# A change to a kernel

A Trainium2 kernel in Tile. Each change is traced through the code before it is run; then its result is given, and at the end why.

## The inputs

From the reference program:

~~~python
D_MODEL = 2048
BATCH = 1
SEQ = 256
DEPTH = 2
DEC_BATCH = 8
DEC_SEQ = 8
PAST_LEN = 1024
PAGE_SIZE = 128
N_META = 16
N_MIXERS = 2
N_HGRN_LAYERS = (DEPTH + 1) // 2
N_SWA_LAYERS = DEPTH // 2
HGRN_EXPAND = 128
HGRN_WIDTH = D_MODEL
HGRN_HEADS = HGRN_WIDTH // HGRN_EXPAND
HGRN_DK = HGRN_EXPAND
HGRN_DV = HGRN_WIDTH // HGRN_HEADS
HGRN_CHUNK = 64
SWA_HEAD_DIM = 64
SWA_Q_HEADS = D_MODEL // SWA_HEAD_DIM
SWA_KV_HEADS = SWA_Q_HEADS // 8
SWA_GROUP = SWA_Q_HEADS // SWA_KV_HEADS
SWA_WIDTH = SWA_Q_HEADS * SWA_HEAD_DIM
SWA_KV_WIDTH = SWA_KV_HEADS * SWA_HEAD_DIM
SWA_SCALE = SWA_HEAD_DIM ** -0.5
WINDOW = 128
SWA_BLOCK = 128
DEEPNORM_ALPHA = (2.0 * DEPTH) ** 0.25
DEEPNORM_BETA = (8.0 * DEPTH) ** -0.25
LN_EPS = 1e-5
RMS_EPS = 1e-6
kernel_name = 'hybrid_hgrn2_swa_sink_deepnorm_step'
_drawn_inputs = setup_inputs
def setup_inputs(seed: int = 0) -> dict:
    key = jax.random.key(seed)
    ks = jax.random.split(key, 16)
    nrm = jax.random.normal
    f32 = jnp.float32
    swa_in_width = 2 * SWA_WIDTH + 2 * SWA_KV_WIDTH
    return {
        'x_prompt': nrm(ks[0], (BATCH, SEQ, D_MODEL), f32),
        'x_sample': nrm(ks[1], (DEC_BATCH, DEC_SEQ, D_MODEL), f32),
        'state_hgrn': 0.5 * nrm(ks[2], (N_HGRN_LAYERS, DEC_BATCH, HGRN_HEADS, HGRN_DK, HGRN_DV), f32),
        'cache_swa_k': nrm(ks[3], (N_SWA_LAYERS, DEC_BATCH, WINDOW, SWA_KV_HEADS, SWA_HEAD_DIM), f32),
        'cache_swa_v': nrm(ks[4], (N_SWA_LAYERS, DEC_BATCH, WINDOW, SWA_KV_HEADS, SWA_HEAD_DIM), f32),
        'meta_tokens': nrm(ks[5], (N_META, D_MODEL), f32),
        'hgrn_w_in': nrm(ks[6], (N_HGRN_LAYERS, D_MODEL, 4 * HGRN_WIDTH), f32) * D_MODEL ** -0.5,
        'hgrn_lb_logits': 0.1 * nrm(ks[7], (DEPTH + 1, HGRN_WIDTH), f32),
        'hgrn_norm_w': 1.0 + 0.02 * nrm(ks[8], (N_HGRN_LAYERS, HGRN_HEADS, HGRN_DV), f32),
        'hgrn_w_out': nrm(ks[9], (N_HGRN_LAYERS, HGRN_WIDTH, D_MODEL), f32) * (HGRN_WIDTH ** -0.5 * DEEPNORM_BETA),
        'swa_w_in': nrm(ks[10], (N_SWA_LAYERS, D_MODEL, swa_in_width), f32) * D_MODEL ** -0.5,
        'swa_sinks': 0.5 * nrm(ks[11], (N_SWA_LAYERS, SWA_Q_HEADS), f32),
        'swa_w_out': nrm(ks[12], (N_SWA_LAYERS, SWA_WIDTH, D_MODEL), f32) * (SWA_WIDTH ** -0.5 * DEEPNORM_BETA),
        'ln_g': 1.0 + 0.02 * nrm(ks[13], (DEPTH, D_MODEL), f32),
        'ln_b': 0.02 * nrm(ks[14], (DEPTH, D_MODEL), f32),
    }
def setup_inputs(seed=0):
    import zlib
    import numpy as np
    out = dict(_drawn_inputs(seed))
    spreads = {}
    factors = {}
    for name, (base, spread) in spreads.items():
        noise = np.random.default_rng([zlib.crc32(name.encode()), seed]).standard_normal(out[name].shape)
        drawn = base * np.exp(spread * noise) if base else spread * noise
        out[name] = __import__('jax').numpy.asarray(drawn.astype(out[name].dtype))
    for name, factor in factors.items():
        out[name] = (out[name] * factor).astype(out[name].dtype)
    return out
~~~

## The kernel

This version passes the check below. Parts that the changes do not touch are left out, as marked.

~~~python
import math
from contextlib import ExitStack
import numpy as np
import concourse.bass as bass
import concourse.tile as tile
from concourse import mybir
from concourse.masks import make_identity
F32 = mybir.dt.float32
F32R = mybir.dt.float32r
U8 = mybir.dt.uint8
AF = mybir.ActivationFunctionType
ALU = mybir.AluOpType
AX = mybir.AxisListType
PSUM = bass.MemoryType.PSUM
P = 128
D = 2048
KT = D // P
NP = 272
NS = 64
T = NP + NS
TX = T + 2
TM = 16
TY = T - TM
H = 16
ALPHA = (2.0 * 2) ** 0.25
LN_EPS = 1e-5
RMS_EPS = 1e-6
KC = 4
NKC = KT // KC
BIG = 1e30
# ... lines 31 to 85 left out
class Stream:
    def __init__(self, env):
        self.e = env
        self.seq = []
        self.cseq = []
        self.i = 0
        self.nr = 0
        self.nc = 0
        self.nh = 0
        self.tick = 0
        self.side = []
    def add(self, tiles, kouter=False, last_first=True):
        if kouter:
            o = [(t, kc) for kc in range(NKC) for t in tiles]
            self.seq += o
            self.cseq += o
            return
        for t in tiles:
            self.cseq += [(t, kc) for kc in range(NKC)]
            ks = list(range(NKC))
            self.seq += [(t, kc) for kc in (ks[-1:] + ks[:-1] if last_first else ks)]
    def spawn(self, g, w=0):
        self.side.append([self.tick + w, g])
    def raw(self, n, eng=None):
        e = self.e
        while self.nr < min(n, len(self.cseq)):
            t, kc = self.cseq[self.nr]
            rk = t.get("rk", 2)
            if kc % rk == 0:
                r = t.get("pool", e.wraw).tile([P, rk * KC, P], F32, tag="raw", name=f"raw_{t['name']}_{kc}")
# ... lines 116 to 124 left out
    def conv_hi(self, n):
        e = self.e
        while self.nh < min(n, len(self.cseq)):
            t, kc = self.cseq[self.nh]
            self.raw(self.nh + 1)
            hi = t.get("cv", e.cv)(kc).tile([P, KC, P], F32R, tag="whi", name=f"whi_{t['name']}_{kc}")
            e.nc.scalar.copy(hi, t["raw", kc])
            t["hi", kc] = hi
            self.nh += 1
    def conv(self, n):
        e = self.e
        while self.nc < min(n, len(self.cseq)):
            t, kc = self.cseq[self.nc]
            self.conv_hi(self.nc + 1)
            lo = t.get("cv", e.cv)(kc).tile([P, KC, P], F32R, tag="wlo", name=f"wlo_{t['name']}_{kc}")
            hi = t.pop(("hi", kc))
            e.nc.vector.tensor_tensor(lo, t.pop(("raw", kc)), hi.bitcast(F32), op=ALU.subtract)
            t["hl", kc] = (hi, lo)
            self.nc += 1
    def add_rows(self, t):
        self.cseq += [(t, k) for k in range(KT)]
        self.seq += [(t, k) for k in range(KT)]
    def step(self):
        self.tick += 1
        ran = 0
        for ent in list(self.side):
            if ent[0] <= self.tick and ran < 2:
                w = next(ent[1], None)
                ran += w != 0
                if w is None:
                    self.side.remove(ent)
                else:
                    ent[0] = self.tick + max(w, 1)
    def drain(self):
        while self.side:
            self.step()
    def run(self):
        e = self.e
        nc = e.nc
        while self.i < len(self.seq):
# ... lines 165 to 175 left out
            if "ps" not in t:
                bank, tag = t.get("bank", (e.pj, "pj"))
                t["ps"] = bank.tile([P, 512], F32, tag=tag, name=f"pj_{t['name']}")
# ... lines 179 to 201 left out
def hybrid_trunk(tc, x_prompt, x_sample, state_hgrn, cache_k, cache_v, meta, w_in0, lb_logits, norm_w, w_out0,
# ... lines 203 to 209 left out
    with es:
        es.enter_context(tc.manual_schedule())
        pool = lambda name, bufs=1, **kw: es.enter_context(tc.tile_pool(name=name, bufs=bufs, **kw))
        cp = pool("const")
        xps = ExitStack()
        xp = xps.enter_context(tc.tile_pool(name="xhl", bufs=1, side="right"))
        e.wraw = pool("wraw", 4)
        e.wcv = pool("wcv", 10)
        e.cv = lambda kc: e.wcv
        e.pj = pool("pj", 3, space=PSUM)
        lv = pool("lv", 2, space=PSUM)
        mm = pool("mm", 3, space=PSUM)
        def ct(name, shape, dt=F32):
            return cp.tile(shape, dt, tag=name, name=name)
        def pm(name):
            return mm.tile([P, 512], F32, tag="mm", name=name)
        xh = [xp.tile([P, TX], F32R, tag=f"xh{k}", name=f"xh{k}") for k in range(KT)]
        xl = [xp.tile([P, TX], F32R, tag=f"xl{k}", name=f"xl{k}") for k in range(KT)]
        ident = ct("ident", [P, P])
# ... lines 229 to 233 left out
        st = Stream(e)
        def split(hi, lo, src):
            nc.scalar.copy(hi, src)
            nc.vector.tensor_tensor(lo, src, hi.bitcast(F32), op=ALU.subtract)
        oes = ExitStack()
        oh, ol = [], []
        def open_oh():
            op0 = oes.enter_context(tc.tile_pool(name="ohl0", bufs=1, side="right"))
            oh.extend(op0.tile([P, T], F32R, tag=f"oh{k}", name=f"oh{k}") for k in range(KT))
            ol.extend(op0.tile([P, T], F32R, tag=f"ol{k}", name=f"ol{k}") for k in range(KT))
        hes = ExitStack()
        hp1 = hes.enter_context(tc.tile_pool(name="hg1", bufs=1))
        hp = hes.enter_context(tc.tile_pool(name="hg2", bufs=2))
        xes = ExitStack()
        xin = xes.enter_context(tc.tile_pool(name="xin", bufs=1, side="right"))
        wst = xes.enter_context(tc.tile_pool(name="wst", bufs=9, side="right"))
        def tile_of(name, col, w, hi, lo, epi, t0=0, n=T):
            return {"name": name, "col": col, "w": w, "xh": hi, "xl": lo, "epi": epi, "t0": t0, "n": n}
        xc = {}
        def load_x(c0, parts=1):
            t = xin.tile([P, 3, 4 * P], F32, tag=f"xin{c0}", name=f"xin{c0}")
            cs = slice(c0 * P, (c0 + 4) * P)
            w = 4 * P // parts
            for o in range(0, 4 * P, w):
                nc.sync.dma_start(t[:, 0:2, o:o + w],
                                  x_prompt[0, :, c0 * P + o:c0 * P + o + w].rearrange("(j p) d -> p j d", p=P))
                if o == 0:
                    nc.sync.dma_start(t[0:64, 2, :], x_sample.rearrange("b s d -> (b s) d")[:, cs])
                    nc.sync.dma_start(t[64:80, 2, :], meta[:, cs])
            for k in range(4):
                xc[c0 + k] = t[:, :, k * P:(k + 1) * P]
        def busy(n):
            for _ in range(n):
                nc.tensor.matmul(pw[:, 0:128], ones, ones, start=True, stop=True)
        def trans_x(k, ps=None, idle=0):
            t = xc[k]
            ps = pm(f"xT{k}") if ps is None else ps
            nc.tensor.transpose(ps[:, 80:208], t[:, 0, :], ident)
            nc.tensor.transpose(ps[:, 208:336], t[:, 1, :], ident)
            busy(idle)
            nc.tensor.transpose(ps[:, 0:80], t[0:80, 2, :], ident[0:80, 0:80])
            nc.scalar.copy(xh[k][:, 0:NP], ps[:, NS:T])
            nc.scalar.copy(xh[k][:, NP:T], ps[:, 0:NS])
            nc.vector.tensor_tensor(xl[k][:, 0:NP], ps[:, NS:T], xh[k][:, 0:NP].bitcast(F32), op=ALU.subtract)
            nc.vector.tensor_tensor(xl[k][:, NP:T], ps[:, 0:NS], xh[k][:, NP:T].bitcast(F32), op=ALU.subtract)
# ... lines 279 to 281 left out
        mkf = hp1.tile([P, 1024], F32, tag="vm", name="mkf")
# ... lines 283 to 285 left out
        ready = {}
        hd = {}
        one = {}
        for nm, w in (("f", 384), ("qp", 384), ("iT", 384), ("at", 3 * 132), ("a32", 96), ("sq0", 288),
                      ("sq1", 288), ("qi0", 177), ("qi1", 177), ("w64", 72)):
            one[nm] = hp1.tile([P, w], F32, tag=nm, name=nm)
            nc.gpsimd.memset(one[nm], 1.0 if nm == "w64" else 0.0)
        kx, qx = ([], []), ([], [])
        for par in range(2):
            for q in range(1, 4):
                for l, nm, w in ((kx, "kx", 384), (qx, "qx", 384)):
                    l[par].append(hp1.tile([P, w], F32, tag=f"{nm}{q}_{par}", name=f"{nm}{q}_{par}"))
                    nc.gpsimd.memset(l[par][-1], 0.0)
        K2 = hp1.tile([P, P], F32, tag="K2", name="K2")
# ... lines 300 to 346 left out
        def padded(dst, src, func):
            func(dst[:, 0:272], src[:, 0:272])
            func(dst[:, 288:352], src[:, 272:336])
        def head_state(h):
            if h not in hd:
                hd[h] = dict(one, sq=one[f"sq{h % 2}"], qi=one[f"qi{h % 2}"])
            return hd[h]
        def epi_f(h):
            def epi(ps):
                d = head_state(h)
                f = d["f"]
                padded(f, ps, lambda o, i: nc.scalar.activation(o, i, AF.Sigmoid))
                kr = hp.tile([P, 384], F32, tag="kr", name=f"kr{h}")
                d["kr"] = kr
                def chain():
                    yield 2
                    nc.vector.tensor_scalar(f, f, oml[:, h:h + 1], lb[:, h:h + 1], op0=ALU.mult, op1=ALU.add)
                    nc.vector.tensor_scalar(kr, f, -1.0, 1.0, op0=ALU.mult, op1=ALU.add)
                st.spawn(chain())
            return epi
        def epi_q(h):
            def epi(ps):
                d = head_state(h)
                padded(d["qp"], ps, lambda o, i: nc.scalar.copy(o, i))
                st.spawn(head_chain(h))
            return epi
        def epi_i(h):
            def epi(ps):
                d = head_state(h)
                padded(d["iT"], ps, lambda o, i: nc.scalar.copy(o, i))
                ready["i", h] = True
            return epi
        def epi_g(h):
            def epi(ps):
                d = head_state(h)
                sg = hp.tile([P, T], F32, tag="sg", name=f"sg{h}", bufs=3)
                nc.scalar.activation(sg, ps, AF.Sigmoid)
                d["sg"] = sg
                def chain():
                    yield 2
                    nc.vector.tensor_tensor(sg, sg, ps, op=ALU.mult)
                    ready["g", h] = True
                st.spawn(chain())
            return epi
        def halves(t, o, m, n, second=False, b0=0):
            v = t[:, o:o + n].rearrange("p (b two m) -> p b two m", two=2, m=m)
            return v[:, b0:, 1 if second else 0, :]
# ... lines 394 to 406 left out
        def total(h, m, tot, n):
            nb = n // (2 * m)
            o = hp.tile([P, nb], F32, tag=f"tot{2 * m}", name=f"tot{h}_{2 * m}")
            tt = tot[:, 0:2 * nb].rearrange("p (b two) -> p b two", two=2)
            nc.vector.tensor_tensor(o, tt[:, :, 0], tt[:, :, 1], op=ALU.mult)
            return o
        def visit0(h, pa=None):
            if pa is not None:
                for li in range(4):
                    level(hd[h], pa, 96 * li, li)
            if 1 <= h <= H:
                wide_levels(h - 1)
            if h >= 2:
                output(h - 2)
            if 1 <= h <= H:
                d = hd[h - 1]
                d["pk"], d["pv"] = pm(f"pk{h - 1}"), pm(f"pv{h - 1}")
                for j in range(3):
                    nc.tensor.transpose(d["pk"][:, j * P:(j + 1) * P],
                                        (d["kr"] if j < 2 else d["kk"][3])[:, j * P:(j + 1) * P], ident)
                for j in range(3):
                    nc.tensor.transpose(d["pv"][:, j * P:(j + 1) * P], d["iT"][:, j * P:(j + 1) * P], ident)
            if h >= 2:
                st.spawn(normed(h - 2), 1)
        def due(h):
            return all(n < 0 or n >= H or (nm, n) in ready
                       for nm, n in (("i", h - 1), ("b", h - 1), ("at", h - 2), ("S", h - 2)))
        def level(d, pl, o, li, wide=True):
            k, q = d["kk"][min(li, 3)], d["qq"][min(li, 3)]
            for blk in range(3):
                for j in range(4 if blk < 2 else 3 if wide else 1):
                    c = blk * 128 + j * 32
                    nc.tensor.matmul(pl[32 * j:32 * j + 32, o + blk * 32:o + blk * 32 + 32], k[:, c:c + 32],
                                     q[:, c:c + 32], start=True, stop=True, tile_position=(0, 32 * j),
                                     skip_group_check=True)
        def wide_levels(h):
            d = hd[h]
            kk, qq = d["kk"], d["qq"]
            pb = d["pb"] = lv.tile([P, 512], F32, tag="lv", name=f"lv{h}_b")
# ... lines 446 to 481 left out
        def pick(d, pl, o, li, wide=True):
            a32 = d["a32"]
            m0 = li * 96
            r = 96 if wide else 32
            nc.vector.copy_predicated(a32[:, 0:64], mk[:, m0:m0 + 64], pl[:, o:o + 64])
            nc.vector.copy_predicated(a32[0:r, 64:96], mk[0:r, m0 + 64:m0 + 96], pl[0:r, o + 64:o + 96])
# ... lines 488 to 503 left out
        def head_chain(h):
# ... lines 505 to 516 left out
            fs = d["fs"] = hp.tile([P, 8], F32, tag="fs", name=f"fs{h}")
# ... lines 518 to 521 left out
            pa = lv.tile([P, 512], F32, tag="lv", name=f"lv{h}_a")
# ... lines 523 to 532 left out
            tot[16] = hp.tile([P, 17], F32, tag="tot16", name=f"tot{h}_16")
            t8v = t8[:, 0:34].rearrange("p (b two) -> p b two", two=2)
            nc.vector.tensor_tensor(tot[16], t8v[:, :, 0], t8v[:, :, 1], op=ALU.mult)
            s0 = d["s0"] = hp.tile([P, 8, P], F32, tag="s0", name=f"s0_{h}")
# ... lines 537 to 548 left out
            tot[32] = total(h, 16, tot[16], 256)
            nc.vector.tensor_scalar(qq[1][:, 271:272], q8[:, 271:272], t16, None, op0=ALU.mult)
            yield 3
            update(kk[1], qq[1], 32, tot[32], 256, kk[2], qq[2])
            nc.scalar.copy(qi[:, 144:161], qq[1][:, 255:272])
            t64 = total(h, 32, tot[32], 256)
            t128 = d["t128"] = hp.tile([P, 2], F32, tag="t128", name=f"t128_{h}")
            nc.vector.tensor_tensor(t128[:, 0:1], t64[:, 2:3], t64[:, 3:4], op=ALU.mult)
            yield 3
            k64 = kk[2]
# ... lines 559 to 563 left out
            nc.scalar.copy(qi[:, 0:64], qq[2][:, 127:191])
            ready["b", h] = True
            if h < H - 1:
                return
            yield 2
            while not due(H):
                yield 0
            yield 2
            visit0(H)
            yield 1
            attended(h)
            st.spawn(states(h), 1)
            while not due(H + 1):
                yield 0
            yield 3
            visit0(H + 1)
        def states(h):
            d = hd[h]
            pk, pv, fs, s0 = d["pk"], d["pv"], d["fs"], d["s0"]
            quick = h >= H - 2
            V = d["V"] = hp1.tile([P, 3, P], F32, tag="V", name=f"V{h}")
            K = hp1.tile([P, 2, P], F32, tag="K", name=f"K{h}")
            nc.scalar.copy(V.rearrange("p j v -> p (j v)"), pv[:, 0:384])
            nc.scalar.copy(K.rearrange("p j v -> p (j v)"), pk[:, 0:256])
            nc.scalar.copy(K2[0:16, :], pk[0:16, 256:384])
            Ks = hp1.tile([96, 2, P], F32R, tag="Ks", name=f"Ks{h}")
            Vs = hp1.tile([96, 2, P], F32R, tag="Vs", name=f"Vs{h}")
            yield 2 if quick else 4
            while h and ("ns", h - 1) not in ready:
                yield 0
            vm = hp1.tile([P, 8, P], F32R, tag="vm", name=f"vm{h}")
            for u in range(2):
                r = slice(32 + 32 * u, 64 + 32 * u)
                for t, src, again, low in ((Ks, pk, 64, 32), (Vs, pv, 32, 64)):
                    nc.scalar.copy(t[0:32, u, :], src[r, 256:384])
                    nc.scalar.copy(t[again:again + 32, u, :], src[r, 256:384])
                    nc.vector.tensor_tensor(t[low:low + 32, u, :], src[r, 256:384], t[0:32, u, :].bitcast(F32),
                                            op=ALU.subtract)
                nc.gpsimd.tensor_tensor(vm[0:96, 4 * u:4 * u + 4, :],
                                        Vs[:, u, :].bitcast(F32).unsqueeze(1).to_broadcast([96, 4, P]),
                                        cst[0:96, 0:4].unsqueeze(2).to_broadcast([96, 4, P]), op=ALU.mult)
                yield (8 if quick else 9) if u else (3 if quick else 4)
            psp = pm(f"psp{h}")
            for j, (a, v) in enumerate(((K[:, 0, :], V[:, 0, :]), (K[:, 1, :], V[:, 1, :]), (K2, V[:, 2, :]))):
                nc.tensor.matmul(psp[:, j * P:(j + 1) * P], a, v, start=True, stop=True, skip_group_check=True)
            pss = []
            for u in range(2):
                pss.append(pm(f"pss{h}_{u}"))
                nc.tensor.matmul(pss[u], Ks[:, u, :], vm[0:96, 4 * u:4 * u + 4, :].rearrange("p b v -> p (b v)"),
                                 start=True, stop=True)
            yield 1
            S = d["S"] = hp1.tile([P, 2, P], F32, tag="S", name=f"S{h}")
            nc.scalar.copy(S[:, 0, :], psp[:, 0:P])
            nc.vector.scalar_tensor_tensor(S[:, 1, :], S[:, 0, :], d["t128"][:, 0:1], psp[:, P:2 * P], op0=ALU.mult,
                                           op1=ALU.add)
            sp = hp1.tile([P, P], F32, tag="sp", name=f"sp{h}")
            nc.vector.scalar_tensor_tensor(sp, S[:, 1, :], d["t16"], psp[:, 2 * P:3 * P], op0=ALU.mult, op1=ALU.add)
            ready["S", h] = True
            nc.sync.dma_start(st_p[0, 0, h], sp)
            ns = hp1.tile([P, 8, P], F32, tag="vm", name=f"ns{h}")
            nc.gpsimd.tensor_tensor(ns, s0, fs.unsqueeze(2).to_broadcast([P, 8, P]), op=ALU.mult)
            yield 3 if quick else 6
            for u in range(2):
                nu = ns[:, 4 * u:4 * u + 4, :].rearrange("p b v -> p (b v)")
                nc.vector.tensor_tensor(nu, nu, pss[u], op=ALU.add)
            nc.sync.dma_start(st_s[0, :, h].rearrange("b k v -> k b v"), ns)
            ready["ns", h] = True
        def normed(h):
            d = hd[h]
            po = d["po"]
            ss = hp.tile([P, 4], F32, tag="ss", name=f"ss{h}")
            osc = hp1.tile([P, 3, P], F32, tag="osc", name=f"osc{h}")
            for j in range(3):
                nc.scalar.activation(osc[:, j, :], po[:, j * P:(j + 1) * P], AF.Square, accum_out=ss[:, j:j + 1])
            nc.vector.tensor_scalar(ss[:, 0:3], ss[:, 0:3], 1.0 / 128, RMS_EPS, op0=ALU.mult, op1=ALU.add)
            nc.gpsimd.tensor_tensor(ss[:, 0:3], ss[:, 0:3], mhalf[:, 0:3], op=ALU.pow)
            yield 4
            nc.vector.tensor_tensor(osc, po[:, 0:384].rearrange("p (j v) -> p j v", j=3),
                                    ss[:, 0:3].unsqueeze(2).to_broadcast([P, 3, P]), op=ALU.mult)
            yield 3
            pt = pm(f"pt{h}")
            for j in range(3):
                nc.tensor.transpose(pt[:, j * P:(j + 1) * P], osc[:, j, :], ident)
            yield 1
            og = hp1.tile([P, T], F32, tag="og", name=f"og{h}")
            sg = d["sg"]
            for o, i, n in ((0, 1, 255), (255, 368, 1), (256, 256, 16), (320, 352, 16)):
                nc.vector.scalar_tensor_tensor(og[:, o:o + n], pt[:, i:i + n], nw[:, h:h + 1], sg[:, o:o + n],
                                               op0=ALU.mult, op1=ALU.mult)
            nc.vector.scalar_tensor_tensor(
                og[:, 272:320].rearrange("p (j w) -> p j w", w=24),
                pt[:, 288:352].rearrange("p (j w) -> p j w", w=32)[:, :, 0:24], nw[:, h:h + 1],
                sg[:, 272:320].rearrange("p (j w) -> p j w", w=24), op0=ALU.mult, op1=ALU.mult)
            split(oh[h], ol[h], og)
        tiles = {}
# ... lines 659 to 666 left out
        st.add(first, kouter=True)
        st.add([tiles[nm, h] for h in range(1, H) for nm in "fqgi"])
# ... lines 669 to 679 left out
        trans_x(1, lv.tile([P, 512], F32, tag="lv", name="xT1"))
# ... lines 681 to 683 left out
        def before(kc):
            if not started:
                started.append(1)
                st.spawn(prologue())
# ... lines 688 to 692 left out
        def epi_z(j):
            def epi(ps):
                if "z2" not in zst:
                    st.drain()
                    hes.close()
                    zp = zes.enter_context(tc.tile_pool(name="z", bufs=1))
                    zst["z2"] = zes.enter_context(tc.tile_pool(name="z2", bufs=2))
                    for nm in ("mean", "m2"):
                        zst[nm] = zp.tile([P, T], F32, tag=nm, name=nm)
                st.spawn(z_chain(j, ps))
            return epi
        def z_chain(j, ps):
            z = zst["z2"].tile([P, T], F32, tag="z", name=f"z{j}")
            zg = zst["z2"].tile([P, TX], F32, tag="zg", name=f"zg{j}")
# ... lines 707 to 717 left out
            else:
                dl = zst["z2"].tile([P, T], F32, tag="dl", name=f"dl{j}")
# ... lines 720 to 732 left out
        def ln_stats():
# ... lines 734 to 739 left out
            dev = zst["z2"].tile([P, T], F32, tag="dl", name="dev")
# ... lines 741 to 756 left out
            for j, (o, n) in enumerate(blks):
                dgs.append(zst["z2"].tile([P, P], F32, tag=f"dg{j}", name=f"dg{j}", bufs=1))
# ... lines 759 to 766 left out
        def unfold(dst, ps, n0, n, name, eng=None):
            gb = L["un"].tile([P, 2], F32, tag="gb", name=f"gb_{name}")
            u = L["un"].tile([P, T], F32, tag="un", name=f"un_{name}")
            yield 1
            nc.scalar.copy(gb, ps[:, n:n + 2])
            yield 2
            nc.vector.scalar_tensor_tensor(u[:, 0:n], nmb[:, n0:n0 + n], gb[:, 0:1], ps[:, 0:n], op0=ALU.mult,
                                           op1=ALU.add)
            (eng or nc.vector).tensor_tensor(u[:, 0:n], u[:, 0:n], rbc[:, n0:n0 + n], op=ALU.mult)
            yield 3 if eng is None else 5
            nc.scalar.activation(dst, u[:, 0:n], AF.Identity, bias=gb[:, 1:2])
            yield 3
# ... lines 779 to 782 left out
        L = {"att": 0, "ngate": 0, "nq": 0}
        def open_l1():
            lp = res.enter_context(tc.tile_pool(name="l1", bufs=1, side="right"))
            L["gp"] = res.enter_context(tc.tile_pool(name="l1g", bufs=6, side="right"))
            L["un"] = res.enter_context(tc.tile_pool(name="un", bufs=2, side="right"))
            L["oT"] = lp.tile([P, KT, TY], F32, tag="oT", name="oT")
            ap1 = aes.enter_context(tc.tile_pool(name="a1", bufs=1))
            L["a1"] = ap1
            L["ap"] = aes.enter_context(tc.tile_pool(name="a2", bufs=2))
            L["cst"] = ap1.tile([P, 1056], F32, tag="masks", name="masks")
            nc.gpsimd.dma_start(L["cst"], consts[:, 8:1064])
            for nm, shape in (("vm1", [P, 256]), ("vm2", [P, 256]), ("vm0", [P, 2, 256]), ("vs", [P, 2, 256]),
                              ("km2", [P, 256]), ("ks", [NS, 256]),
                              ("sk", [P, 32]), ("sks", [P, 8])):
                L[nm] = ap1.tile(shape, F32, tag=nm, name=nm)
            for q in range(2):
                L["t2", q] = ap1.tile([P, 384], F32, tag=f"t2_{q}", name=f"t2_{q}")
# ... lines 800 to 803 left out
            for q in range(4):
                for nm in ("kzh", "kzl"):
                    L[nm, q] = ap1.tile([P, NP + 16], F32R, tag=f"{nm}{q}", name=f"{nm}{q}")
                L["knz", q] = ap1.tile([P, NS], F32, tag=f"knz{q}", name=f"knz{q}")
                L["qs", q] = ap1.tile([P, 8, 4, 8], F32, tag=f"qs{q}", name=f"qs{q}")
            for q in range(2):
                L["kzs", q] = ap1.tile([P, 4, P], F32, tag=f"kzs{q}", name=f"kzs{q}")
        def epi_k(i):
            def epi(ps):
# ... lines 813 to 817 left out
                kT = L["ap"].tile([P, T], F32, tag="kT", name=f"kT{i}")
                ksw = L["ap"].tile([P, T], F32, tag="ksw", name=f"ksw{i}")
# ... lines 820 to 827 left out
                    def spread(src, u, half):
                        q, r = 2 * i + u, slice(64 * half, 64 * half + 64)
                        for o, k, n in ((0, 0, NP),) if half else ((0, 16, 128), (128, 0, 16), (144, 144, 128)):
                            split(L["kzh", q][r, o:o + n], L["kzl", q][r, o:o + n], src[r, k:k + n])
                        nc.gpsimd.tensor_copy(L["knz", q][r, :], src[r, NP:T])
# ... lines 833 to 845 left out
        def out_cache(dp, ds, cache, a, b):
            nc.sync.dma_start(dp[0, 0].rearrange("s h d -> s (h d)"), a)
            nc.sync.dma_start(ds[0, :, 0:120].rearrange("b s h d -> b (s h d)"),
                              cache[0, :, 8:128].rearrange("b s h d -> b (s h d)"))
            for bb in range(8):
                nc.sync.dma_start(ds[0, bb, 120:128].rearrange("s h d -> s (h d)"), b[8 * bb:8 * bb + 8, :])
        def epi_v(i):
            def epi(ps):
                vT = L["ap"].tile([P, T], F32, tag="kT", name=f"vT{i}")
                def chain():
                    yield from unfold(vT, ps, 0, T, f"v{i}")
                    v0 = L["ap"].tile([P, 4, 16], F32, tag="v0", name=f"v0_{i}", bufs=1)
# ... lines 858 to 865 left out
                    v2 = L["ap"].tile([P, P], F32, tag="v2", name=f"v2_{i}", bufs=1)
# ... lines 867 to 882 left out
        def epi_qq(j):
            def epi(ps):
                L["att"] = 1
                st.spawn(query_chain(j, ps))
            return epi
# ... lines 888 to 903 left out
        def query_chain(j, pq):
            q = j // 4
            ap = L["ap"]
            qf = ap.tile([P, TY], F32, tag="qf", name=f"qf{j}")
            yield from unfold(qf, pq, TM, TY, f"q{j}")
            qh = ap.tile([P, 256], F32R, tag="qh", name=f"qh{j}", bufs=2)
            ql = ap.tile([P, 256], F32R, tag="ql", name=f"ql{j}", bufs=2)
# ... lines 911 to 931 left out
        def visit(n, qq=None):
# ... lines 933 to 938 left out
            if n < KT:
                qh, ql = qq
                kh, kl = L["kzh", n // 4], L["kzl", n // 4]
                pa = [lv.tile([P, 512], F32, tag="lv", name=f"s{c}{n}") for c in "ab"]
                for own in range(2):
                    t0 = 0 if own == 0 else 128
                    for i, (a, b) in enumerate(((ql, kh), (qh, kl), (qh, kh))):
                        for h in range(2):
                            r = halves2[h]
# ... lines 948 to 953 left out
                            nc.tensor.matmul(pa[h][:, o:o + w], a[r, t0:t0 + 128], ks, start=i == 0,
                                             stop=i == 2, tile_position=(64 * h, 0), skip_group_check=True)
            j = n - 1
            if 0 <= j < KT:
                sm = L["p", j]
                p1, p2 = pm(f"p1_{j}"), pm(f"p2_{j}")
                for h in range(2):
                    nc.tensor.transpose(p1[:, 256 * h:256 * h + 128], sm[:, 256 + 160 * h:384 + 160 * h], ident)
                    nc.tensor.transpose(p1[:, 256 * h + 128:256 * h + 256], sm[:, 544 * h:544 * h + 128], ident)
                for h in range(2):
                    nc.tensor.transpose(p2[:, 128 * h:128 * h + 128], sm[:, 544 * h + 128:544 * h + 256], ident)
                nc.tensor.transpose(p2[0:32, 256:384], sm[:, 384:416], ident)
            px = None
            for kind in ("keys", "trans"):
                if kind in todo:
                    q, u = todo[kind]
                    px = e.pj.tile([P, 512], F32, tag="pj", name=f"{'ck' if kind == 'keys' else 'st'}{q}_{u}")
                    if kind == "keys":
                        cd = L["cd", u]
                        for i in range(4):
                            nc.tensor.transpose(px[:, 128 * i:128 * i + 128], cd[:, i].rearrange("p h d -> p (h d)"),
                                                ident)
                    else:
                        for i in range(3):
                            nc.tensor.transpose(px[:, 128 * i:128 * i + 128],
                                                L["sp", q, u][:, 128 * i:128 * i + 128], ident)
            po = None
            j2 = n - 2
            if j2 >= 0:
                po = pm(f"ao{j2}")
            if 0 <= j2 < KT:
                vs = slice(64 * (j2 // 4), 64 * (j2 // 4) + 64)
                t1, t2 = L["t1", j2], L["t2", j2 % 2]
                for v in ("vm1", "vm2", "vm0"):
                    for h in range(2):
                        o, w, l, t = {"vm1": (0, 256, L[v], t1[:, 256 * h:256 * h + 256]),
                                      "vm2": (128, 128, L[v], t2[:, 128 * h:128 * h + 128]),
                                      "vm0": (0, 128, L["vm0"][:, h], t2[:, 256:384])}[v]
                        nc.tensor.matmul(po[halves2[h], o:o + w], l[:, vs], t, start=v == "vm1", stop=v != "vm1",
                                         tile_position=(0, 64 * h), skip_group_check=True)
            if "out" in todo:
                q, u = todo["out"]
                vs = slice(64 * q, 64 * q + 64)
                ts, cv = L["ts"], L["cv", u]
                for h in range(2):
                    nc.tensor.matmul(po[halves2[h], 256:384], L["vs"][:, h, vs], ts[:, 128:256], start=True,
                                     stop=False, tile_position=(0, 64 * h), skip_group_check=True)
                for i in range(4):
                    for h in range(2):
                        c = 256 * h + 32 * i
                        nc.tensor.matmul(po[halves2[h], 256 + 32 * i:288 + 32 * i], cv[:, i, :], ts[:, c:c + 32],
                                         start=False, stop=i == 3, tile_position=(0, 64 * h), skip_group_check=True)
            yield 1
            if n < KT:
                g = softmax_chain(n, pa)
                st.spawn(g, next(g))
            if 0 <= j < KT:
                t1 = ap.tile([P, 512], F32, tag="t1", name=f"t1_{j}")
                t2 = L["t2", j % 2]
                L["t1", j] = t1
                nc.scalar.copy(t1, p1)
                nc.scalar.copy(t2[:, 0:256], p2[:, 0:256])
                nc.scalar.copy(t2[0:32, 256:384], p2[0:32, 256:384])
            if "keys" in todo:
                q, u = todo["keys"]
                nc.scalar.copy(L["kzs", u].rearrange("p b k -> p (b k)"), px)
            if 0 <= j2 < KT:
                nc.scalar.copy(L["oT"][:, j2, 0:256], po[:, 0:256])
            if "trans" in todo:
                ts = ap.tile([P, 384], F32, tag="ts", name=f"ts{n}", bufs=1)
                L["ts"] = ts
                nc.scalar.copy(ts, px[:, 0:384])
            if "out" in todo:
                yield 2
                q, u = todo["out"]
                nc.vector.tensor_copy(
                    L["oT"][:, 4 * q:4 * q + 4, 256 + 32 * u:288 + 32 * u].rearrange("p j (b t) -> p j b t", t=8),
                    po[:, 256:384].rearrange("p (b j t) -> p j b t", j=4, t=8))
            if "load" in todo:
                yield 1 if "out" in todo else 3
                q, u = todo["load"]
                cd = ap.tile([P, 4, 2, 64], F32, tag="cd", name=f"cd{q}_{u}")
                for half in range(2):
                    nc.sync.dma_start(cd[:, :, half, :],
                                      cache_k[0, 4 * u:4 * u + 4, :, q, :].rearrange("b s d -> s b d"))
                cv = ap.tile([P, 4, 64], F32, tag="cv", name=f"cv{q}_{u}")
# ... lines 1040 to 1044 left out
        def softmax_chain(n, pa):
            ap = L["ap"]
            sm = ap.tile([P, 1088], F32, tag="sm", name=f"sm{n}")
            stat = ap.tile([P, 16], F32, tag="stat", name=f"stat{n}")
            for h in range(2):
                m0 = 0 if h else 656
                nc.vector.scalar_tensor_tensor(sm[:, 400 * h:400 * h + 400], pa[h][:, 0:400], 0.125,
                                               L["cst"][:, m0:m0 + 400], op0=ALU.mult, op1=ALU.add)
            nc.vector.tensor_reduce(stat[:, 0:2], sm[:, 256:544].rearrange("p (h k) -> p h k", h=2), axis=AX.X,
                                    op=ALU.max)
            nc.vector.tensor_reduce(stat[:, 2:4], sm.rearrange("p (h k) -> p h k", h=2)[:, :, 0:256], axis=AX.X,
                                    op=ALU.max)
            sink4 = ap.tile([P, 2, 2], F32, tag="sink4", name=f"sink4_{n}")
            nc.gpsimd.tensor_copy(sink4, L["sk"][:, 2 * n:2 * n + 2].unsqueeze(1).to_broadcast([P, 2, 2]))
            parts = [sm[:, 256:400], sm[:, 400:544], sm[:, 0:256], sm[:, 544:800]]
            yield from softmax(stat, parts, sink4.rearrange("p a h -> p (a h)"))
            L["p", n] = sm
        def sample_scores(q, u):
            ap = L["ap"]
            knz, qs = L["knz", q], L["qs", q]
            ps = [lv.tile([P, 512], F32, tag="lv", name=f"ss{c}{q}_{u}") for c in "ab"]
# ... lines 1066 to 1074 left out
            sm = ap.tile([P, 384], F32, tag="sms", name=f"sms{q}_{u}")
            stat = ap.tile([P, 16], F32, tag="stats", name=f"stats{q}_{u}")
# ... lines 1077 to 1081 left out
            def rest():
                yield from softmax(stat, [sm[:, 192 * h:192 * h + 192] for h in range(2)],
                                   L["sks"][:, 2 * q:2 * q + 2])
                L["sp", q, u] = sm
            st.spawn(rest())
        def epi_gg(j):
            def epi(ps):
                g = L["gp"].tile([P, TY], F32, tag="g", name=f"g1_{j}")
                def chain():
# ... lines 1091 to 1093 left out
                    if "oh1" not in L:
                        aes.close()
                        op1 = les.enter_context(tc.tile_pool(name="ohl1", bufs=1))
                        L["gs"] = res.enter_context(tc.tile_pool(name="gs", bufs=2, side="right"))
                        L["oh1"] = [op1.tile([P, 384], F32R, tag=f"ph{k}", name=f"ph{k}") for k in range(KT)]
                        L["ol1"] = [op1.tile([P, TY], F32R, tag=f"pl{k}", name=f"pl{k}") for k in range(KT)]
                    sg = L["gs"].tile([P, TY], F32, tag="gsig", name=f"gsig{j}")
                    nc.scalar.activation(sg, g, AF.Sigmoid)
                    nc.vector.tensor_tensor(g, g, L["oT"][:, j, :], op=ALU.mult)
# ... lines 1103 to 1115 left out
        Y = {"n": 0}
        LT = KT - 4
        def residuals(tiles, pause):
            for j in tiles:
# ... lines 1120 to 1123 left out
                r = Y["p1"].tile([P, 384 if late else TY], F32, tag="resl" if late else "res", name=f"res{j}")
# ... lines 1125 to 1136 left out
        def opening():
# ... lines 1138 to 1140 left out
            yp = yes.enter_context(tc.tile_pool(name="y", bufs=1))
            Y["p2"] = yes.enter_context(tc.tile_pool(name="y2", bufs=3))
            for nm, shape in (("bn", [P, 3, LT, 6]), ("ag", [P, 3, 15]), ("mv", [P, 3, 2]), ("nm", [P, 3]),
                              ("rs", [P, 3]), ("nr", [P, 1]), ("zs", [P, D // 2]), ("z", [P, 2, D])):
                Y[nm] = yp.tile(shape, F32, tag=f"y{nm}", name=f"y{nm}")
# ... lines 1146 to 1165 left out
            Y["cv"] = yes.enter_context(tc.tile_pool(name="wcx", bufs=6, side="right"))
            yl = yes.enter_context(tc.tile_pool(name="ygb", bufs=1, side="right"))
            for nm, src in (("g", ln_g), ("b", ln_b)):
                t = Y[nm] = yl.tile([P, D], F32, tag=f"y{nm}", name=f"y{nm}")
# ... lines 1170 to 1173 left out
                t = Y[nm + "s"] = yl.tile([P, D // 2], F32, tag=f"y{nm}s", name=f"y{nm}s")
# ... lines 1175 to 1180 left out
        def epi_y(j):
            def epi(ps):
                while "z" not in Y:
                    st.step()
                def chain():
                    yield 1 + 4 * j if j < 3 else 1
                    z = Y["p2"].tile([P, 3 * P], F32, tag="z1", name=f"z1_{j}")
# ... lines 1188 to 1215 left out
        def block(t, k, b):
            hi, lo = (x.rearrange("p k c -> p (k c)") for x in t["hl", k])
            oh, ol = L["oh1"][k], L["ol1"][k]
            cs = slice(128 * b, 128 * b + 128)
            pairs = [(oh, lo), (oh, hi)] if b == 2 else [(oh, lo), (ol, hi), (oh, hi)]
            for i, (x, w) in enumerate(pairs):
                nc.tensor.matmul(t["ps", b], x[:, cs], w, start=k == 0 and i == 0,
                                 stop=k == KT - 1 and i == len(pairs) - 1)
                if i != 1:
                    st.step()
        def rows(t, k):
            if k == 0:
                for b, (pool_, tag) in enumerate(((lv, "lv"), (lv, "lv"), (mm, "mm"))):
                    t["ps", b] = pool_.tile([P, 512], F32, tag=tag, name=f"yr{b}")
# ... lines 1230 to 1242 left out
        def moments(b, n):
            mv, rs, nm = Y["mv"][:, b, :], Y["rs"][:, b:b + 1], Y["nm"][:, b:b + 1]
            nc.vector.bn_aggr(mv, Y["ag"][:, b, 0:n])
            nc.gpsimd.tensor_tensor(rs, mv[:, 1:2], mhalf[:, 0:1], op=ALU.pow)
            nc.vector.tensor_scalar(nm, mv[:, 0:1], -1.0, None, op0=ALU.mult)
            return rs, nm
        def centred(z, g, nm):
            nc.vector.scalar_tensor_tensor(z, z, nm, g, op0=ALU.add, op1=ALU.mult)
        def scaled(z, b, rs):
            nc.vector.scalar_tensor_tensor(z, z, rs, b, op0=ALU.mult, op1=ALU.add)
# ... lines 1253 to 1305 left out
        def before_y(kc):
            while not gated:
                st.step()
            if "p1" not in Y:
                Y["p1"] = yes.enter_context(tc.tile_pool(name="y1", bufs=4))
                st.spawn(residuals(range(LT), 0))
                st.spawn(residuals(range(LT, KT), 14))
                st.spawn(opening())
            for t in yt:
                t["xh"], t["xl"] = gated["xh"], gated["xl"]
# ... lines 1316 to 1322 left out
_INS = ['x_prompt', 'x_sample', 'state_hgrn', 'cache_swa_k', 'cache_swa_v', 'meta_tokens', 'hgrn_w_in',
        'hgrn_lb_logits', 'hgrn_norm_w', 'hgrn_w_out', 'swa_w_in', 'swa_sinks', 'swa_w_out', 'ln_g', 'ln_b']
_OUTS = [((1, 256, 2048), 'float32'), ((8, 8, 2048), 'float32'), ((1, 1, 16, 128, 128), 'float32'),
         ((1, 8, 16, 128, 128), 'float32'), ((1, 1, 128, 4, 64), 'float32'), ((1, 1, 128, 4, 64), 'float32'),
         ((1, 8, 128, 4, 64), 'float32'), ((1, 8, 128, 4, 64), 'float32')]
def _sink_rows(s):
    p = np.arange(P)
    cols = [8 * (c // 2) + 2 * ((p // 8) % 4) + c % 2 for c in range(8)]
    return np.ascontiguousarray(s[0][np.stack(cols, 1)])
def kernel(**inputs):
# ... lines 1333 to 1338 left out
    for name, a in vals:
        arrays[f"in_{name}_dram"] = a
        args.append(nc.dram_tensor(f"in_{name}_dram", a.shape, mybir.dt.from_np(a.dtype), kind="ExternalInput").ap())
    for i, (shape, dtype) in enumerate(_OUTS):
        dt = mybir.dt.from_np(np.dtype(dtype))
        args.append(nc.dram_tensor(f"out_{i}_dram", shape, dt, kind="ExternalOutput").ap())
# ... lines 1345 to 1349 left out
~~~

## The check

Each version is built for the chip and then run in the instruction-level simulator with its race detector on. The run must end, and the outputs must be finite and agree with the reference within bounds. A version can fail by a data race, a semaphore race, a deadlock, NaN or inf, wrong values, a read of memory that it has not written, or a refusal by the build. The simulator fills memory that was never written with NaN and refuses most reads of bytes that still belong to an earlier tile. Tile gives a tile its slot at its first write; tiles of one tag take their slots in the order in which the code first writes them, while other ready work may be reordered; a deadlock over slots is found when the kernel is built.

## Change 1, to the kernel above

~~~diff
--- before.py
+++ after.py
@@ -430,7 +430,8 @@
                 st.spawn(normed(h - 2), 1)
         def due(h):
             return all(n < 0 or n >= H or (nm, n) in ready
-                       for nm, n in (("i", h - 1), ("b", h - 1), ("at", h - 2), ("S", h - 2)))
+                       for nm, n in (("i", h - 1), ("b", h - 1), ("at", h - 2), ("S", h - 2),
+                                      ("Ks", h - 2)) + ((("ns", h - 2),) if h == H else ()))
         def level(d, pl, o, li, wide=True):
             k, q = d["kk"][min(li, 3)], d["qq"][min(li, 3)]
             for blk in range(3):
@@ -565,7 +566,6 @@
             ready["b", h] = True
             if h < H - 1:
                 return
-            yield 2
             while not due(H):
                 yield 0
             yield 2
@@ -575,7 +575,7 @@
             st.spawn(states(h), 1)
             while not due(H + 1):
                 yield 0
-            yield 3
+            yield 1
             visit0(H + 1)
         def states(h):
             d = hd[h]
@@ -588,7 +588,28 @@
             nc.scalar.copy(K2[0:16, :], pk[0:16, 256:384])
             Ks = hp1.tile([96, 2, P], F32R, tag="Ks", name=f"Ks{h}")
             Vs = hp1.tile([96, 2, P], F32R, tag="Vs", name=f"Vs{h}")
-            yield 2 if quick else 4
+            psp = []
+            def behind_chunks():
+                psp.append(pm(f"psp{h}"))
+                for j, (a, v) in enumerate(((K[:, 0, :], V[:, 0, :]), (K[:, 1, :], V[:, 1, :]), (K2, V[:, 2, :]))):
+                    nc.tensor.matmul(psp[0][:, j * P:(j + 1) * P], a, v, start=True, stop=True, skip_group_check=True)
+            def evicted():
+                S = d["S"] = hp1.tile([P, 2, P], F32, tag="S", name=f"S{h}")
+                nc.scalar.copy(S[:, 0, :], psp[0][:, 0:P])
+                nc.vector.scalar_tensor_tensor(S[:, 1, :], S[:, 0, :], d["t128"][:, 0:1], psp[0][:, P:2 * P],
+                                               op0=ALU.mult, op1=ALU.add)
+                sp = d["sp"] = hp1.tile([P, P], F32, tag="sp", name=f"sp{h}")
+                nc.vector.scalar_tensor_tensor(sp, S[:, 1, :], d["t16"], psp[0][:, 2 * P:3 * P], op0=ALU.mult,
+                                               op1=ALU.add)
+                ready["S", h] = True
+            if quick:
+                yield 4
+                behind_chunks()
+                yield 1
+                evicted()
+                yield 2
+            else:
+                yield 13
             while h and ("ns", h - 1) not in ready:
                 yield 0
             vm = hp1.tile([P, 8, P], F32R, tag="vm", name=f"vm{h}")
@@ -602,30 +623,27 @@
                 nc.gpsimd.tensor_tensor(vm[0:96, 4 * u:4 * u + 4, :],
                                         Vs[:, u, :].bitcast(F32).unsqueeze(1).to_broadcast([96, 4, P]),
                                         cst[0:96, 0:4].unsqueeze(2).to_broadcast([96, 4, P]), op=ALU.mult)
-                yield (8 if quick else 9) if u else (3 if quick else 4)
-            psp = pm(f"psp{h}")
-            for j, (a, v) in enumerate(((K[:, 0, :], V[:, 0, :]), (K[:, 1, :], V[:, 1, :]), (K2, V[:, 2, :]))):
-                nc.tensor.matmul(psp[:, j * P:(j + 1) * P], a, v, start=True, stop=True, skip_group_check=True)
+                if u:
+                    ready["Ks", h] = True
+                yield (8 if quick else 11) if u else (3 if quick else 5)
+            if not quick:
+                behind_chunks()
             pss = []
             for u in range(2):
                 pss.append(pm(f"pss{h}_{u}"))
                 nc.tensor.matmul(pss[u], Ks[:, u, :], vm[0:96, 4 * u:4 * u + 4, :].rearrange("p b v -> p (b v)"),
                                  start=True, stop=True)
             yield 1
-            S = d["S"] = hp1.tile([P, 2, P], F32, tag="S", name=f"S{h}")
-            nc.scalar.copy(S[:, 0, :], psp[:, 0:P])
-            nc.vector.scalar_tensor_tensor(S[:, 1, :], S[:, 0, :], d["t128"][:, 0:1], psp[:, P:2 * P], op0=ALU.mult,
-                                           op1=ALU.add)
-            sp = hp1.tile([P, P], F32, tag="sp", name=f"sp{h}")
-            nc.vector.scalar_tensor_tensor(sp, S[:, 1, :], d["t16"], psp[:, 2 * P:3 * P], op0=ALU.mult, op1=ALU.add)
-            ready["S", h] = True
-            nc.sync.dma_start(st_p[0, 0, h], sp)
+            if not quick:
+                evicted()
             ns = hp1.tile([P, 8, P], F32, tag="vm", name=f"ns{h}")
             nc.gpsimd.tensor_tensor(ns, s0, fs.unsqueeze(2).to_broadcast([P, 8, P]), op=ALU.mult)
-            yield 3 if quick else 6
+            yield 6
             for u in range(2):
                 nu = ns[:, 4 * u:4 * u + 4, :].rearrange("p b v -> p (b v)")
                 nc.vector.tensor_tensor(nu, nu, pss[u], op=ALU.add)
+            yield 3
+            nc.sync.dma_start(st_p[0, 0, h], d["sp"])
             nc.sync.dma_start(st_s[0, :, h].rearrange("b k v -> k b v"), ns)
             ready["ns", h] = True
         def normed(h):
@@ -640,7 +658,9 @@
             yield 4
             nc.vector.tensor_tensor(osc, po[:, 0:384].rearrange("p (j v) -> p j v", j=3),
                                     ss[:, 0:3].unsqueeze(2).to_broadcast([P, 3, P]), op=ALU.mult)
-            yield 3
+            yield 4
+            while h >= H - 3 and h < H - 1 and ("Ks", h + 1) not in ready:
+                yield 0
             pt = pm(f"pt{h}")
             for j in range(3):
                 nc.tensor.transpose(pt[:, j * P:(j + 1) * P], osc[:, j, :], ident)
@@ -953,30 +973,6 @@
                                 o, w, ks = 144, 256, b[r, 16:272]
                             nc.tensor.matmul(pa[h][:, o:o + w], a[r, t0:t0 + 128], ks, start=i == 0,
                                              stop=i == 2, tile_position=(64 * h, 0), skip_group_check=True)
-            j = n - 1
-            if 0 <= j < KT:
-                sm = L["p", j]
-                p1, p2 = pm(f"p1_{j}"), pm(f"p2_{j}")
-                for h in range(2):
-                    nc.tensor.transpose(p1[:, 256 * h:256 * h + 128], sm[:, 256 + 160 * h:384 + 160 * h], ident)
-                    nc.tensor.transpose(p1[:, 256 * h + 128:256 * h + 256], sm[:, 544 * h:544 * h + 128], ident)
-                for h in range(2):
-                    nc.tensor.transpose(p2[:, 128 * h:128 * h + 128], sm[:, 544 * h + 128:544 * h + 256], ident)
-                nc.tensor.transpose(p2[0:32, 256:384], sm[:, 384:416], ident)
-            px = None
-            for kind in ("keys", "trans"):
-                if kind in todo:
-                    q, u = todo[kind]
-                    px = e.pj.tile([P, 512], F32, tag="pj", name=f"{'ck' if kind == 'keys' else 'st'}{q}_{u}")
-                    if kind == "keys":
-                        cd = L["cd", u]
-                        for i in range(4):
-                            nc.tensor.transpose(px[:, 128 * i:128 * i + 128], cd[:, i].rearrange("p h d -> p (h d)"),
-                                                ident)
-                    else:
-                        for i in range(3):
-                            nc.tensor.transpose(px[:, 128 * i:128 * i + 128],
-                                                L["sp", q, u][:, 128 * i:128 * i + 128], ident)
             po = None
             j2 = n - 2
             if j2 >= 0:
@@ -1003,10 +999,36 @@
                         c = 256 * h + 32 * i
                         nc.tensor.matmul(po[halves2[h], 256 + 32 * i:288 + 32 * i], cv[:, i, :], ts[:, c:c + 32],
                                          start=False, stop=i == 3, tile_position=(0, 64 * h), skip_group_check=True)
+            j = n - 1
+            if 0 <= j < KT:
+                sm = L["p", j]
+                p1, p2 = pm(f"p1_{j}"), pm(f"p2_{j}")
+                for h in range(2):
+                    nc.tensor.transpose(p1[:, 256 * h:256 * h + 128], sm[:, 256 + 160 * h:384 + 160 * h], ident)
+                    nc.tensor.transpose(p1[:, 256 * h + 128:256 * h + 256], sm[:, 544 * h:544 * h + 128], ident)
+                for h in range(2):
+                    nc.tensor.transpose(p2[:, 128 * h:128 * h + 128], sm[:, 544 * h + 128:544 * h + 256], ident)
+                nc.tensor.transpose(p2[0:32, 256:384], sm[:, 384:416], ident)
+            px = None
+            for kind in ("keys", "trans"):
+                if kind in todo:
+                    q, u = todo[kind]
+                    px = e.pj.tile([P, 512], F32, tag="pj", name=f"{'ck' if kind == 'keys' else 'st'}{q}_{u}")
+                    if kind == "keys":
+                        cd = L["cd", u]
+                        for i in range(4):
+                            nc.tensor.transpose(px[:, 128 * i:128 * i + 128], cd[:, i].rearrange("p h d -> p (h d)"),
+                                                ident)
+                    else:
+                        for i in range(3):
+                            nc.tensor.transpose(px[:, 128 * i:128 * i + 128],
+                                                L["sp", q, u][:, 128 * i:128 * i + 128], ident)
             yield 1
             if n < KT:
                 g = softmax_chain(n, pa)
                 st.spawn(g, next(g))
+            if 0 <= j2 < KT:
+                nc.scalar.copy(L["oT"][:, j2, 0:256], po[:, 0:256])
             if 0 <= j < KT:
                 t1 = ap.tile([P, 512], F32, tag="t1", name=f"t1_{j}")
                 t2 = L["t2", j % 2]
@@ -1017,8 +1039,6 @@
             if "keys" in todo:
                 q, u = todo["keys"]
                 nc.scalar.copy(L["kzs", u].rearrange("p b k -> p (b k)"), px)
-            if 0 <= j2 < KT:
-                nc.scalar.copy(L["oT"][:, j2, 0:256], po[:, 0:256])
             if "trans" in todo:
                 ts = ap.tile([P, 384], F32, tag="ts", name=f"ts{n}", bufs=1)
                 L["ts"] = ts
~~~

### Trace

1. The diff, hunk by hunk.
 - `due`: adds keys `("Ks", h - 2)`, and `("ns", h - 2)` when `h == H`.
 - `head_chain` tail: drops `yield 2`; `yield 3` becomes `yield 1` before `visit0(H + 1)`.
 - `states`, first part: closures `behind_chunks` (PSUM tag "mm", tile psp) and `evicted` (tags "S", "sp"); early calls for quick heads 14 and 15; `yield 13` for the others.
 - `states`, second part: sets `ready["Ks", h]`, changes yields, moves the `st_p` DMA next to the `st_s` DMA.
 - `normed`: `yield 4`, then a wait on `("Ks", h + 1)` for h = 13 and 14 before pt.
 - `visit`, three hunks: the po matmuls now precede the p1, p2 and px transposes (tags "mm", "pj"); the copy of po precedes the t1 and t2 copies.

2. Can the new `due` keys stay false for ever? `ready["Ks", h] = True` is set at u = 1 of the loop, for every h, before the final yield. `("ns", 14)` is set at the end of states(14). For h = 2 the key is ("Ks", 0); for h = 1 the index is -1 and `n < 0` passes. For h = 17 the keys are S 15 and Ks 15, since "i" and "b" have n = 16 >= H. states(14) waits only on ("ns", 13), set by states(13), and none of these waits for visit 16. The chain of waits points backwards.

3. Can `normed`'s wait close a cycle? normed(13) waits for Ks 14, normed(14) for Ks 15; normed(15) is excluded by `h < H - 1`. states(15) is spawned after `visit0(H)`, whose `due(16)` reads nothing that normed sets: its keys are i 15, b 15, at 14, S 14, Ks 14, ns 14. states(14)'s spawn lies in unprinted code. normed(13) is waited on by no `ready` key printed. `yield 0` does not count against the cap (`ran += w != 0`), so polling does not starve others.

4. Is `psp` a list used before it is filled? `evicted` reads `psp[0]`; in quick, `behind_chunks()` precedes it by one tick, and in the other branch `behind_chunks()` precedes the pss matmuls. `d["sp"]` is set in `evicted`, before the DMA that reads it. K, V and K2 have been written above both calls. The same three matmul shapes, [128,128] into 128-column pieces of one bank, are kept; each has `start=True` and nothing accumulates across them, so cleared bits do no harm. The Trainium skill says a `first_mm` clears bits, not data.

5. The mm tag has three slots. Quick head 14: visit0(15) writes po13, pk14, pv14 (taking po from `output`, unprinted, as a pm tile). pk and pv are read until u = 1, `src[r, 256:384]`. psp14 therefore needs po13's slot. normed(13) is spawned with wait 1 and reads po last in the osc multiply four ticks later, about t+5. In the printed twin for head 15, `visit0(H)` at t, `yield 1`, attended, `st.spawn(states(h), 1)` gives a start at t+2 and psp at t+6. The multiply is emitted first. pt13 is held back by the Ks wait, so it does not take that slot between.

6. After u = 1 of quick head 15, pk15, pv15 and psp15 are all read: psp by `evicted` one tick after its matmuls. pt14 takes one slot and po15 (visit 17) another. pss15_0 and pss15_1 come 8 ticks after Ks; pt14 is read one tick after its transposes, so pss takes two slots while po15 sits in at most one. normed(15) reads po15 last before pt15. pt15 then uses po15's slot while pss waits its 6 ticks. Three at most.

7. Ordinary head, h = 5: psp, pss0 and pss1 are all wanted about 30 ticks after the states start. pt4 is written about 9 ticks after the visit and read one later. pk5 and pv5 are free after Ks. Could visit0(7) come between Ks 5 and psp5? `due(7)` needs S 5, set in `evicted` after pss is written. pss is read 6 ticks after S, so a visit straight after S would ask for pk while pss still lacks its reader. The earlier text had that same interval, `yield 6` after S, but with S about 12 ticks sooner. The number of ticks per head is in `run` (partly left out), so this stays open.

8. The sp tag has one slot, and its DMA now trails S by 6 + 3 ticks. For 15: visit 16 requires ns 14, set after the sp14 DMA. For 14: `evicted` comes about seven ticks after visit 15, which requires S 13; the sp13 DMA comes nine ticks after S 13. If visit 15 ran on the very tick of S 13, sp14's write would be emitted ahead of the DMA. That DMA depends only on sp13 and the earlier sync queue, so even then no printed line makes it wait for sp14.

9. Are S, K, V overwritten early? S14 is read by output(14) in visit0(16); S15 is written after that visit. S13 is read in visit0(15), before states(14). V and K of h are read by psp(h), and the next visit needs S(h), set after it. For the quick heads Ks and vm of 14 are read by pss14, and `("ns", 14)` guards visit 16. vm(h) also waits for ns(h - 1), which shares tag "vm".

10. s0 and fs have two slots in hp and are now read about 12 ticks later. In an ordinary head the gpsimd multiply is emitted in the same resume as S(h). Head h + 2's s0 is placed in `head_chain` after pa, where the visit apparently belongs; the exact place of `due` there is left out. fs comes above pa, so the same reservation holds.

11. osc, one slot: osc13 is last read by pt13 after Ks 14, and osc14 comes after visit 16, hence after ns 14. osc14 is read after Ks 15; normed(15) starts at least two ticks past that, behind normed(14) in the side list. sg has three slots: sg13, sg14 and sg15 fit, and no later head asks for one.

12. `visit`: does moving po first read anything not written? po uses t1 and t2 of j2 = n - 2, written by the preceding visit; t2 parity for j = n - 1 differs. "out" reads `L["ts"]` from an earlier visit, and this visit's ts is written only after `yield 1`. At n = 0 po is None; at n = 1, j = 0 runs p1 and p2 only; at n = 8, po, p1, p2 take three slots whose previous holders were copied in the visit before. At n = 17 j = 16 is skipped and po stays. The "out" reader of po columns 256:384 keeps its place after `yield 2`. px still uses pj in the same order relative to other pj tiles. The scalar copies swap order, with disjoint targets.

13. Legality: gpsimd operands remain SBUF (ns, s0, fs); psp is read by scalar and vector with one PSUM input each. The moved DMA reads SBUF. Nothing grows in SBUF.

14. No fault is established. The riskiest new access is psp for quick heads, written while pk and pv still hold two of three mm slots; it is closed by the osc multiply emitted a tick earlier together with the `("Ks", h + 1)` wait that holds pt back. The remaining doubt is a slot deadlock if the longer `yield 13`/`yield 11` overruns a head's ticks. The forecast is a pass.

Verdict before the run: it passes the check (chance of passing: 75 in 100).

### Result

The version passed the check.

## Why change 1 passed

A near version deadlocked:

~~~text
DeadlockException: Deadlock detected!
Tile psp15_8473 (needed by I-8474, InstMatmult from kernel.py::594) is waiting for a slot of tag 'mm' of pool 'mm' (bufs=3); all of that tag's slots are held by pk15_8417, po14_8399, pv15_8418.
Tile ns14_8494 (needed by I-8495, InstTensorTensor from kernel.py::637) is waiting for a slot of tag 'vm' of pool 'hg1' (bufs=1); all of that tag's slots are held by vm14_8338.
Tile raw_z4_0_8499 (needed by I-8500, InstDMACopy from kernel.py::121) is waiting for a slot of tag 'raw' of pool 'wraw' (bufs=4); all of that tag's slots are held by raw_z0_2_8085, raw_z1_2_8107, raw_z2_2_8216, raw_z3_2_8274.
[cut]
~~~

From that version to this one:

~~~diff
--- before.py
+++ after.py
@@ -428,8 +428,9 @@
                     nc.tensor.transpose(d["pv"][:, j * P:(j + 1) * P], d["iT"][:, j * P:(j + 1) * P], ident)
             if h >= 2:
-                st.spawn(normed(h - 2), 6 if h == H else 1)
+                st.spawn(normed(h - 2), 1)
         def due(h):
             return all(n < 0 or n >= H or (nm, n) in ready
-                       for nm, n in (("i", h - 1), ("b", h - 1), ("at", h - 2), ("S", h - 2)))
+                       for nm, n in (("i", h - 1), ("b", h - 1), ("at", h - 2), ("S", h - 2),
+                                      ("Ks", h - 2)) + ((("ns", h - 2),) if h == H else ()))
         def level(d, pl, o, li, wide=True):
             k, q = d["kk"][min(li, 3)], d["qq"][min(li, 3)]
@@ -575,5 +576,5 @@
             while not due(H + 1):
                 yield 0
-            yield 4
+            yield 1
             visit0(H + 1)
         def states(h):
@@ -623,5 +624,7 @@
                                         Vs[:, u, :].bitcast(F32).unsqueeze(1).to_broadcast([96, 4, P]),
                                         cst[0:96, 0:4].unsqueeze(2).to_broadcast([96, 4, P]), op=ALU.mult)
-                yield (9 if quick else 11) if u else (3 if quick else 5)
+                if u:
+                    ready["Ks", h] = True
+                yield (8 if quick else 11) if u else (3 if quick else 5)
             if not quick:
                 behind_chunks()
@@ -657,4 +660,6 @@
                                     ss[:, 0:3].unsqueeze(2).to_broadcast([P, 3, P]), op=ALU.mult)
             yield 4
+            while h >= H - 3 and h < H - 1 and ("Ks", h + 1) not in ready:
+                yield 0
             pt = pm(f"pt{h}")
             for j in range(3):
~~~

The tightest place is `psp15`, written while `pk15` and `pv15` hold two of the three `mm` slots. Their last reads, the `src[r, 256:384]` lines, come after `psp15`, so only `po14` can give up a slot.

With `visit0(H)` at tick t, `st.spawn(normed(h - 2), 1)` starts `normed(14)` at t+1, and its `osc` multiply, the last read of `po14`, is emitted at t+5. `states(15)` starts at t+2 and reaches `behind_chunks()` at t+6. The reader is ahead.

The near version had `6 if h == H else 1`: the squares fall at t+6 and the multiply at t+10, behind `psp15` and behind the vector reads of `psp15` in `evicted` at t+7. `psp15` needs `po14`'s slot; `po14`'s reader sits behind instructions that need `psp15`. The message names exactly `pk15, po14, pv15`.

`ns14` waiting on `vm14` shows `visit0(16)` ran before `states(14)` had finished. Likely the `pss14` matmuls, which read `vm14`, stood behind `psp15` on the tensor queue. The added key `("ns", h - 2)` for `h == H` rules that out here. Either edit alone is not run.

The deciding rule, that the last read of a slot's old tile must not stand behind an instruction that waits for the new tile, comes from the code's order and the message.

On a chip. No chip run of this version is shown, and a pass in the simulator leaves that open.

The trace in hindsight. Step 5 decided it: the `po` multiply at t+5 precedes `psp` at t+6, the very order that the near version broke.

Step 5 is false in "pt13 is held back by the Ks wait, so it does not take that slot between": `yield 4` puts `pt13` at t+9 at the earliest, already after `psp`. Step 14 repeats this by crediting the `Ks` wait for `psp`; `psp` does not need it.

Step 6 is false in "while pss waits its 6 ticks": `yield 1` plus `yield 6` makes 7.

Step 2 is false in "For h = 17 the keys are S 15 and Ks 15": `("at", h - 2)` gives at 15 as well, and 15 is below `H`.

Step 8 is false in "its DMA now trails S by 6 + 3 ticks" for the quick heads: there `evicted` comes early, and the yields after it add up to 2 + 3 + 8 + 1 + 6 + 3 = 23. Nine holds for the other heads, head 13 included. Step 10's "about 12 ticks later" likewise holds only for the ordinary heads; for the quick ones the yields before `ns` grow from 14 to 19.

Step 5's `po` in `mm` rested on the left-out `output`; the message confirms it for `po14`. The pass settles the doubt of steps 7 and 14 about the ticks per head with `yield 13` and `yield 11`, and step 8's about `sp`.

To carry over. When a coroutine's start is delayed or a tile's first write is moved earlier in a tag whose slots are all in use, count ticks to see that the last reader of the one slot that can be freed does not stand behind an instruction that waits for that write.
